# A change to a kernel

A Trainium2 kernel in raw Bass. Each change is traced through the code before it is run; then its result is given, and at the end why.

## The inputs

From the reference program:

~~~python
D_MODEL = 1024
BATCH = 1
SEQ = 512
DEPTH = 2
DEC_BATCH = 8
DEC_SEQ = 8
PAST_LEN = 4096
PAGE_SIZE = 128
POOL_WIDTH = D_MODEL // 2
POOL_WINDOWS = (2, 4, 8, 16)
POOL_GROUPS = len(POOL_WINDOWS)
POOL_GROUP_DIM = POOL_WIDTH // POOL_GROUPS
POOL_BUF = max(POOL_WINDOWS) - 1
RET_WIDTH = D_MODEL - POOL_WIDTH
RET_HEADS = 4
RET_HEAD_DIM = RET_WIDTH // RET_HEADS
RET_CHUNK = 128
ROPE_BASE = 10000.0
IN_WIDTH = POOL_WIDTH + 4 * RET_WIDTH
N_EXPERT_GROUPS = 4
EXPERTS_PER_GROUP = 4
N_EXPERTS = N_EXPERT_GROUPS * EXPERTS_PER_GROUP
EXPERT_TOP_K = 2
D_EXPERT = D_MODEL // 4
RMS_EPS = 1e-6
GN_EPS = 1e-5
kernel_name = "hybrid_pool_retention_hmoe_step"
_drawn_inputs = setup_inputs
def setup_inputs(seed: int = 0) -> dict:
    key = jax.random.key(seed)
    ks = jax.random.split(key, 20)
    f32 = jnp.float32
    nrm = lambda k, s, sc: jax.random.normal(k, s, f32) * sc
    return {
        "x_prompt": nrm(ks[0], (BATCH, SEQ, D_MODEL), 1.0),
        "x_sample": nrm(ks[1], (DEC_BATCH, DEC_SEQ, D_MODEL), 1.0),
        "cache_pool": nrm(ks[2], (DEPTH, DEC_BATCH, POOL_BUF, POOL_WIDTH), 1.0),
        "state_ret": nrm(ks[3], (DEPTH, DEC_BATCH, RET_HEADS, RET_HEAD_DIM, RET_HEAD_DIM), 0.5),
        "norm_mix": 1.0 + nrm(ks[4], (DEPTH, D_MODEL), 0.02),
        "w_in": nrm(ks[5], (DEPTH, D_MODEL, IN_WIDTH), D_MODEL ** -0.5),
        "w_pool": nrm(ks[6], (DEPTH, POOL_GROUPS, POOL_GROUP_DIM, POOL_GROUP_DIM), POOL_GROUP_DIM ** -0.5),
        "pool_scale": 1.0 + nrm(ks[7], (DEPTH, POOL_WIDTH), 0.1),
        "ret_gn": 1.0 + nrm(ks[8], (DEPTH, RET_WIDTH), 0.02),
        "w_out": nrm(ks[9], (DEPTH, D_MODEL, D_MODEL), D_MODEL ** -0.5),
        "norm_ffn": 1.0 + nrm(ks[10], (DEPTH, D_MODEL), 0.02),
        "w_router_group": nrm(ks[11], (DEPTH, D_MODEL, N_EXPERT_GROUPS), D_MODEL ** -0.5),
        "b_router_group": nrm(ks[12], (DEPTH, N_EXPERT_GROUPS), 0.01),
        "w_router_expert": nrm(ks[13], (DEPTH, D_MODEL, N_EXPERTS), D_MODEL ** -0.5),
        "b_router_expert": nrm(ks[14], (DEPTH, N_EXPERTS), 0.01),
        "w_gate": nrm(ks[15], (DEPTH, N_EXPERTS, D_MODEL, D_EXPERT), D_MODEL ** -0.5),
        "w_up": nrm(ks[16], (DEPTH, N_EXPERTS, D_MODEL, D_EXPERT), D_MODEL ** -0.5),
        "w_down": nrm(ks[17], (DEPTH, N_EXPERTS, D_EXPERT, D_MODEL), D_EXPERT ** -0.5),
        "norm_final": 1.0 + nrm(ks[18], (D_MODEL,), 0.02),
    }
def setup_inputs(seed=0):
    import zlib
    import numpy as np
    out = dict(_drawn_inputs(seed))
    spreads = {}
    factors = {'ret_gn': 3.214, 'b_router_group': 2.782, 'b_router_expert': 11.819, 'norm_final': 8.385}
    for name, (base, spread) in spreads.items():
        noise = np.random.default_rng([zlib.crc32(name.encode()), seed]).standard_normal(out[name].shape)
        drawn = base * np.exp(spread * noise) if base else spread * noise
        out[name] = __import__('jax').numpy.asarray(drawn.astype(out[name].dtype))
    for name, factor in factors.items():
        out[name] = (out[name] * factor).astype(out[name].dtype)
    return out
~~~

## The kernel

This version passes the check below. Parts that the changes do not touch are left out, as marked.

~~~python
from contextlib import ExitStack
import numpy as np
import concourse.bass as bass
from concourse import mybir
ALU = mybir.AluOpType
ACT = mybir.ActivationFunctionType
AX = mybir.AxisListType
F32 = mybir.dt.float32
F32R = mybir.dt.float32r
BF16 = mybir.dt.bfloat16
I32 = mybir.dt.int32
U32 = mybir.dt.uint32
P = 128
# ... lines 14 to 17 left out
NT = 5
# ... lines 19 to 25 left out
NE, NG, EPG = 16, 4, 4
# ... lines 27 to 49 left out
def constant_tables():
# ... lines 51 to 62 left out
        same = (i // chunk == j // chunk) & (i >= j)
        e = np.exp(-((j % chunk) + 1.0).astype(f)[:, None, :] * log_g[None, :, None])
        return np.where(same[:, None, :], e, 0).astype(f) * scale
    def row_eps(chunk):
        return EPS_GN * np.exp(-2.0 * ((p % chunk) + 1.0).astype(f)[:, None] * log_g[None])
    def kdecay(chunk):
        return np.exp((chunk - 1.0 - (p % chunk)).astype(f)[:, None] * log_g[None]) * scale
    def kdecay_sample(first):
        late = np.where(np.arange(NH) >= first, f(DECS), f(0))[None]
        return np.exp(((DECS - 1.0 - (p % DECS)).astype(f)[:, None] - late) * log_g[None]) * scale
    invc = np.zeros((NH, 16), f)
    for g, w in enumerate((2, 4, 8, 16)):
        invc[g] = 1.0 / np.minimum(w, np.arange(16) + 1)
    seq_mask = (p[:, None] // DECS == np.arange(DECB)[None]) & (p[:, None] < NSAMP)
    valid = np.ones((P, NT), f)
    valid[NSAMP:, LAST] = 0
    parts = {
        "ident": np.eye(P), "inv": np.broadcast_to(invc[None], (P, NH, 16)),
        "cos": np.cos(ang), "sin": np.sin(ang), "nsin": -np.sin(ang),
        "decay": np.stack([decay(P), decay(DECS)], 1),
        "cosT": np.concatenate([np.cos(ang)[:, :LAST]] * 2, 2).transpose(2, 1, 0),
        "sinT": np.concatenate([np.sin(ang)[:, :LAST], -np.sin(ang)[:, :LAST]], 2).transpose(2, 1, 0),
        "gneps": np.stack([row_eps(P), row_eps(DECS)], 1),
        "kdec": np.stack([kdecay(P)] + [kdecay_sample(0 if L + 1 < NL else LATE) for L in range(NL)], 1),
        "seqm": seq_mask,
        "least": np.broadcast_to(np.where(valid > 0, f(3.5), f(9))[:, :, None], (P, NT, NG)),
        "tie": np.broadcast_to(np.where(np.arange(4)[None] < np.arange(4)[:, None], np.finfo(f).tiny, f(0)), (P, 4, 4)),
        "turn": np.broadcast_to(np.arange(NT, dtype=f) * P, (P, 2 * NT, NT)),
        "nth": np.broadcast_to(np.arange(NT, dtype=f) + 1, (P, 2 * NT, NT)),
        "pair": np.stack([np.broadcast_to(p[:, None], (P, 2 * NT)), np.broadcast_to(np.arange(2 * NT) + 1, (P, 2 * NT))], 2)
        * np.tile(valid, 2)[:, :, None],
    }
    at, cols, n = {}, [], 0
    for k, a in parts.items():
        a = np.asarray(a, f).reshape(P, -1)
        at[k] = (n, n + a.shape[1])
# ... lines 99 to 105 stand in the diff
def build(nc, a, o):
    at, _, _, chunk_decay = constant_tables()
    ncst = max(v[1] for v in at.values())
    rest = (ncst - at["inv"][1]) // len(CST_AT)
    cst_cuts = [0] + [at["inv"][1] + rest * i for i in range(len(CST_AT))] + [ncst]
    ctx = ExitStack()
    with ctx:
        top = [((nc.sbuf_base + 63) // 64) * 64]
        def place(nbytes):
            off = top[0]
            top[0] += (nbytes + 31) // 32 * 32
            assert top[0] <= nc.SBUF_PARTITION_SIZE_BYTES, top[0]
            return off
        def tile(name, shape, dt=F32, off=None):
# ... lines 120 to 126 stand in the diff
        wpool = tile("wpool", [P, NH, P], off=wpool_at)
        pscale = tile("pscale", [P, NH])
        gn_at = place(4096)
        gnrow = tile("gnrow", [P, PW], off=gn_at)
        cpT = tile("cpT", [P, NH, DECB * BUF], off=gn_at + 2048)
        wr = tile("wr", [P, KC, 20])
        gcol = tile("gcol", [P, 2, NL, KC])
        rbias = tile("rbias", [P, 20])
        wring = place(4096 * SPL)
        wh = [tile(f"wh{i}", [P, PW], F32R, off=wring + 2048 * i) for i in range(SPL)]
        wl = [tile(f"wl{i}", [P, PW], F32R, off=wring + 2048 * (SPL + i)) for i in range(SPL)]
        e0 = place(24 * 1024)
        shared = place(48 * 1024)
        slot_at = [e0, shared, shared + 24 * 1024]
        wgu = [tile(f"wgu{s}", [P, KC, 2 * F], off=slot_at[s]) for s in range(3)]
        wdn = [tile(f"wdn{s}", [P, 2, D], off=slot_at[s] + 16 * 1024) for s in range(3)]
        gul = [tile(f"gul{s}", [P, KC, 2 * F], F32R, off=slot_at[s]) for s in range(3)]
        dnl = [tile(f"dnl{s}", [P, 2, D], F32R, off=slot_at[s] + 16 * 1024) for s in range(3)]
        z = tile("z", [P, NT, 4, PW], off=shared)
        x_in = tile("x_in", [P, KC, SEQ + NSAMP], off=shared)
        raw = [tile(f"raw{i}", [P, PW], off=shared + 40 * 1024 + 2048 * i) for i in range(RAW)]
        region = place(40 * 1024)
        hT = tile("hT", [P, KC, TOK], F32R, off=region)
        lT = tile("lT", [P, KC, TOK], F32R, off=region + 20 * 1024)
        xT = tile("xT", [P, KC, TOK], off=region)
        hg = [tile(f"hg{i}", [P, D], off=region + 4096 * i) for i in range(3)]
        y = [tile(f"y{i}", [P, D], off=region + 4096 * (3 + i)) for i in range(3)]
        hgTh = tile("hgTh", [P, KC, P], F32R, off=region + 4096 * 6)
        hgTl = tile("hgTl", [P, KC, P], F32R, off=region + 4096 * 7)
        act = tile("act", [P, F], off=region + 4096 * 9)
        actTh = tile("actTh", [P, 2, P], F32R, off=region + 4096 * 9 + 1024)
        actTl = tile("actTl", [P, 2, P], F32R, off=region + 4096 * 9 + 2048)
        endTh = tile("endTh", [P, 2, P], F32R, off=region + 4096)
        endTl = tile("endTl", [P, 2, P], F32R, off=region + 4096 + 1024)
        pidx = tile("pidx", [P, NT * NE], U32, off=region + 4096 * 9 + 3072)
        tidx = tile("tidx", [P, NT * NE], U32, off=region + 4096 * 9 + 3072 + 320)
        tmpf = tile("tmpf", [P, NT * NE], off=region + 4096 * 9 + 3072 + 640)
# ... lines 164 to 170 stand in the diff
        named = tile("named", [P, 2 * NT, 2 * NE], off=tab + 5760)
        turn1 = tile("turn1", [P, 2 * NT], off=tab + 7104)
        in_turn = tile("in_turn", [P, 2 * NT], off=tab + 7168)
        reached = tile("reached", [P, 2 * NT, NT], off=tab + 7232)
        hotturn = tile("hotturn", [P, 2 * NT, NT], off=tab + 7456)
        small_tab = tile("small_tab", [P, NT * NE], off=tab + 7680)
        hgT = tile("hgT", [P, KC, P], off=region + 4096 * 6)
        actT = tile("actT", [P, 2, P], off=region + 4096 * 9 + 1024)
        back = [tile(f"back{i}", [P, D], off=shared + 4096 * i) for i in range(2 * NT)]
        r12 = place(12 * 1024)
        eh = [tile(f"eh{i}", [P, 2 * PW], F32R, off=wring + 4096 * i if i < 4 else r12 + 4096 * (i - 4)) for i in range(6)]
        gdiag = tile("gdiag", [P, 2, 2, P], off=wring + 8 * 1024)
        unat = tile("unat", [P, NT, PW], off=r12)
        uT_at = place(4 * UW)
        def heads_tile(name, off):
            return tile(name, [P, NH, P], off=off)
        qT, kT = heads_tile("qT", r12), heads_tile("kT", r12 + 2048)
        scT = [heads_tile("scT0", r12 + 6144), heads_tile("scT1", gn_at + 2048)]
        kd = [heads_tile("kd0", r12 + 8192), heads_tile("kd1", e0 + 20 * 1024)]
        rt = [r12 + 8192]
        def route(name, shape, dt=F32):
            off = rt[0]
            rt[0] += (int(np.prod(shape[1:])) * (2 if dt == BF16 else 4) + 31) // 32 * 32
            assert rt[0] <= r12 + 12 * 1024
            return tile(name, shape, dt, off)
        lg = route("lg", [P, NT, 20])
        gd = route("gd", [P, NT, 4])
        gds = route("gds", [P, NT, 4])
# ... lines 199 to 205 stand in the diff
        padded = route("padded", [P, NT, EPG + NE], BF16)
        of_two = route("of_two", [P, NT, EPG + NE], BF16)
        of_four = route("of_four", [P, NT, NE], BF16)
        taken = padded[:, :, EPG:]
        picked = route("picked", [P, 2, NT, NE])
        small = route("small", [P, 16, NT])
        pgate = tile("pgate", [P, 2, NT])
        gate_end = tile("gate_end", [P, 1])
        shut = tile("shut", [P, 1])
        gidx = tile("gidx", [P, 1], U32)
        sidx = tile("sidx", [P, 1], U32)
        most_f = tile("most_f", [P, 1])
        most = tile("most", [P, 1], I32)
        ss = tile("ss", [P, NT])
        ss2 = tile("ss2", [P, NT])
        ssb = tile("ssb", [P, NT])
        rms = tile("rms", [P, NT])
        rstd = tile("rstd", [P, NT])
        bnst = tile("bnst", [P, NH, 6])
        mv = tile("mv", [P, NH, 2])
        gnrt = tile("gnrt", [P, NH])
        gnrs = tile("gnrs", [P, NH])
        gnv = tile("gnv", [P, NH])
        msq = tile("msq", [P, NT])
        eps = tile("eps", [P, 2])
        warm = tile("warm", [P, 3])
        still = tile("still", [P, P], BF16)
        s0_at = [place(4096) for i in range(2)]
        s0 = [tile(f"s0{h}", [P, DECB, P], off=(s0_at + [region + 20 * 1024, region + 24 * 1024])[h]) for h in range(NH)]
        s0_end = [tile(f"s0_end{h}", [P, DECB, P], off=s0_at[h]) for h in range(LATE)]
        kv_end = tile("kv_end", [P, 2 * LATE, P], off=region + 32 * 1024)
        s_out = [s0[2], tile("s_out3", [P, DECB, P], off=region + 32 * 1024)]
        kd_late = tile("kd_late", [P, NH - LATE, P], off=wpool_at)
        st = tile("st", [P, NH, P])
        d_at = place(4 * (TOK + 16 + 2 * UW))
# ... lines 241 to 263 left out
        ps = [twin[i // 2][:, i % 2, :] for i in range(8)]
# ... lines 265 to 272 left out
        dn_ld = [[sem(f"dn_ld{s}_{k}") for k in range(2)] for s in range(3)]
        gu3_ld = [sem(f"gu3_ld{h}") for h in range(2)]; dn3_ld = [sem(f"dn3_ld{k}") for k in range(2)]
        gat = [sem(f"gat{i}") for i in range(3)]
        early_ld = [sem("early_ld0"), sem("early_ld1")]
        xn_st = sem("xn_st"); upool_st = sem("upool_st"); st_st = sem("st_st")
        s0_st = sem("s0_st"); late_st = sem("late_st"); y_sc = [sem(f"y_sc{i}") for i in range(3)]
        out_st = sem("out_st")
        ready0 = sem("ready0"); still_set = sem("still_set"); sq_done = sem("sq_done"); rms_done = sem("rms_done"); xn_done = sem("xn_done")
        tr_done = sem("tr_done"); hi_done = sem("hi_done"); lo_done = sem("lo_done")
        whi = sem("whi"); wlo = sem("wlo"); wpe = sem("wpe"); zmm = sem("zmm")
        zfree = [sem(f"zfree{i}") for i in range(ZB)]
        xmm = sem("xmm"); xw = sem("xw"); xw_part = sem("xw_part"); z_part = sem("z_part"); z_sum = sem("z_sum"); sg_done = sem("sg_done")
        ut_done = sem("ut_done"); uT_done = sem("uT_done"); win_done = sem("win_done"); d_done = sem("d_done")
        yp_done = sem("yp_done"); phi = sem("phi"); plo = sem("plo")
        rope = sem("rope"); kd_done = sem("kd_done"); qk_tr = sem("qk_tr"); qk_ev = sem("qk_ev")
        sc_mm = sem("sc_mm"); sc_ev = sem("sc_ev"); o_mm = sem("o_mm"); kv_mm = sem("kv_mm");         st_ready = sem("st_ready"); o_ev = sem("o_ev"); o_back = sem("o_back"); gn_st = sem("gn_st"); gn_rt = sem("gn_rt")
        gn_free = sem("gn_free"); on_done = sem("on_done"); on_tr = sem("on_tr"); ohi = sem("ohi"); olo = sem("olo")
        vb_done = sem("vb_done"); skv_mm = sem("skv_mm"); s_new = sem("s_new"); s_late = sem("s_late")
        names_p = sem("names_p"); names_b = sem("names_b"); rstd_done = sem("rstd_done"); lg_mm = sem("lg_mm"); exp_out = sem("exp_out")
        xg_done = sem("xg_done")
        taken_done = sem("taken_done"); pos_mm = sem("pos_mm")
        tab_ready = sem("tab_ready"); tab_mm = sem("tab_mm"); tidx_done = sem("tidx_done"); most_done = sem("most_done")
        ghi = sem("ghi"); glo = sem("glo"); gpe = sem("gpe")
        dhi = sem("dhi"); dlo = sem("dlo"); dpe = sem("dpe")
        t_mm = sem("t_mm"); hg_hi = sem("hg_hi"); hg_lo = sem("hg_lo"); silu_done = sem("silu_done")
        act_done = sem("act_done"); at_mm = sem("at_mm"); at_hi = sem("at_hi"); at_lo = sem("at_lo")
        yA = sem("yA"); yV = sem("yV")
        comb = sem("comb"); gdiag_done = sem("gdiag_done"); sum_mm = sem("sum_mm")
        ov = [{k: sem(f"ov{L}_{k}") for k in ("ld", "g", "t", "h", "gu", "s", "a", "at", "aT", "d", "y", "sc")}
              for L in range(NL)]
        dve_chain = sem("dve_chain"); pool_chain = sem("pool_chain")
        def c(name, *shape):
            v = cst[:, at[name][0]:at[name][1]]
            if len(shape) == 1:
                return v.rearrange("p (a b) -> p a b", a=shape[0])
            if len(shape) == 2:
# ... lines 309 to 316 stand in the diff
        def heads(ap):
            return ap.rearrange("p (h d) -> p h d", h=NH)
        def q_turned(h, t):
            return qT[:, h, 0:NSAMP] if t == LAST else z[:, h, OFFS["q"], t * P:(t + 1) * P]
        def keys_there(L, t):
            return (NT + 1) * L + (NT + 1 if t == LAST else t + 1)
        def over(ap, n, dim=1):
            v = ap.unsqueeze(dim)
            shape = list(v.shape)
            shape[dim] = n
            return v.to_broadcast(shape)
        ZUSES = [len(range(b, 5 * NT, ZB)) for b in range(ZB)]
        EUSES = [len(range(s, NE, 3)) for s in range(3)]
        HI_LAST, LO_LAST = slice(SEQ, SEQ + NSAMP), slice(SEQ + NSAMP, TOK)
        def hi_cols(t):
            return HI_LAST if t == LAST else slice(t * P, (t + 1) * P)
        def lo_part(hi, lo, t):
            return (hi, LO_LAST) if t == LAST else (lo, slice(t * P, (t + 1) * P))
        def tokens(t):
            return NSAMP if t == LAST else P
        def term(t, k):
            return back[NT * k + t]
        def end_loads(L):
            return 64 * (L + 1) + (48 if L + 1 == NL else 0)
        def raw_there(eng, L, s):
            S = W_STEPS * L + s
            firsts = len(range(S % RAW, min(S + 1, KC), RAW))
            eng.wait_ge(raw_ld[S % RAW], 16 * (S // RAW + 1 + firsts))
        def mix_hi_done(L):
            return 15 * L - 2
        def mix_lo_done(L):
            return 15 * L - 1
        def ffn_hi_done(L):
            return 15 * L + KC
        def ffn_lo_done(L):
            return 15 * L + KC + 1
# ... lines 353 to 452 left out
        def _(sp):
# ... lines 454 to 532 left out
            def load_cst(i):
                cols = slice(cst_cuts[i], cst_cuts[i + 1])
                sp.dma_start(cst[:, cols], a["cst"][:, cols]).then_inc(cst_ld if i else small_ld, 16)
            def first_loads(s):
# ... lines 537 to 547 left out
                if s == CST_AT[-1] + 1:
                    late_tables(0)
                    sp.dma_start(tri[:, :], a["tri"]).then_inc(cst_ld, 16)
# ... lines 551 to 648 left out
        def _(pool):
            chain = [0]
            def link(ins):
                chain[0] += 1
                ins.then_inc(pool_chain, 1)
                pool.wait_ge(pool_chain, chain[0])
# ... lines 655 to 657 left out
            def rotate(L, t, qk):
# ... lines 659 to 661 left out
                cosb = cs.unsqueeze(1).unsqueeze(1).to_broadcast([P, NH, 2, HALF])
                pool.tensor_tensor(ropA[:, :, :, :], v, cosb, ALU.mult)
                pool.tensor_tensor(ropB[:, :, 0, :], v[:, :, 1, :], over(ns, NH), ALU.mult)
                link(pool.tensor_tensor(ropB[:, :, 1, :], v[:, :, 0, :], over(sn, NH), ALU.mult))
                last = pool.tensor_tensor(v, ropA[:, :, :, :], ropB[:, :, :, :], ALU.add)
# ... lines 667 to 671 left out
            def rotate_turned(L, h):
# ... lines 673 to 678 left out
                link(pool.tensor_tensor(v, turnA[:, :], turnB[:, :], ALU.add))
            def window(L, g):
# ... lines 681 to 684 left out
                for r in range(g + 1):
# ... lines 686 to 688 left out
                    pool.tensor_tensor(dst[:, lo:UW], src[:, lo:UW], src[:, lo - n:UW - n], ALU.add).then_inc(win_done, 1)
# ... lines 690 to 710 left out
            for L in range(NL):
# ... lines 712 to 736 left out
                for h in range(LATE, NH):
# ... lines 738 to 742 left out
                    pool.tensor_tensor(vb[h][:, :, :], over(zq(LAST, "v")[:, h * P:(h + 1) * P], DECB),
                                       c("seqm").unsqueeze(2).to_broadcast([P, DECB, P]), ALU.mult).then_inc(vb_done, 1)
                pool.wait_ge(gain_ld, 64 * L + 16)
                for half in range(2):
                    cols = slice(512 * half, 512 * half + 512)
# ... lines 748 to 757 left out
                pool.tensor_tensor(name_b[:, :, :, :], over(both[:, :, :, :].rearrange("p k t e -> p (k t) e"), 2, 2), blocks, ALU.mult).then_inc(names_b, 1)
# ... lines 759 to 802 left out
        def _(sc):
# ... lines 804 to 818 left out
            def ffn_square(L, t, half):
# ... lines 820 to 822 left out
                cols = slice(512 * half, 512 * half + 512)
# ... lines 824 to 845 left out
            def gate_diagonals():
                sc.wait_ge(gain_ld, end_loads(NL - 1))
                for j, t in enumerate(BY_PE):
                    for k in range(2):
                        if t == LAST:
                            rows = slice(NSAMP * k, NSAMP * k + NSAMP)
# ... lines 852 to 893 left out
            def gu_hi(L, e, s, n, pairs=range(4)):
                X = NE * L + e
                for p in pairs:
# ... lines 897 to 901 left out
                    if not first(e) and not (second(e) and p < 2):
                        sc.wait_ge(gpe, X * 4 + (p - 3))
                    sc.activation(gu_split(e, p)[:, :], gu_pair(wgu, wgu3, e, s, p), ACT.Copy).then_inc(ghi, 1)
            def dn_hi(L, e, s, n, ks=range(2)):
                X = NE * L + e
                for k in ks:
                    sc.wait_ge((dn3_ld if ahead(e) else dn_ld[s])[k], loaded(L, e, s, n) * 16)
                    if final(e):
                        sc.wait_ge(gpe, X * 4 + (k + 1))
                    elif first(e):
                        sc.wait_ge(gpe, (X + 1) * 4 + (k + 1))
                    else:
                        sc.wait_ge(dpe, X * 2 + (k - 1))
                    sc.activation(dn_split(e, k)[:, :], dn_chunk(wdn, wdn3, e, s, k), ACT.Copy).then_inc(dhi, 1)
            def rows_hi(L, e, halves=range(2)):
                for half in halves:
                    ks = slice(4 * half, 4 * half + 4)
                    if first(e) and half == 0:
                        sc.wait_ge(t_mm, rows_turned(L, e, 0) - 1)
                        sc.activation(hgTh[:, 0:2, :], ps[3][:, 0:2 * P].rearrange("p (k c) -> p k c", k=2), ACT.Copy).then_inc(hg_hi, 1)
                        ks = slice(2, 4)
# ... lines 923 to 937 left out
            def expert(L, e, s, n):
                X = NE * L + e
# ... lines 940 to 945 left out
                sc.wait_ge(gpe, X * 4 + 4)
# ... lines 947 to 954 left out
                sc.wait_ge(at_mm, X + 1)
# ... lines 956 to 1156 left out
        def _(pe):
# ... lines 1158 to 1179 left out
            def idle_turns(bank, n):
                for _ in range(n):
                    pe.matmul(ps[bank][:, :], still[:, :], over(still[:, :], 4), start=True, stop=True)
# ... lines 1183 to 1200 left out
            def expert(L, e, s, n):
                X = NE * L + e
                early = isinstance(e, int) and e < 2
                if early:
                    early_gu(L, e, s)
                    if not first(e):
                        pe.wait_ge(act_done, X)
                        act_t().then_inc(at_mm, 1)
                else:
                    pe.wait_ge(act_done, X)
                for p in range(2 if early else 0, 4):
# ... lines 1212 to 1214 left out
                    if p % 2 == 0:
                        pe.wait_ge(hg_lo, X * 2 + (p // 2 + 1))
                    pe.wait_ge(glo, X * 4 + (p + 1))
                    for k in (2 * p, 2 * p + 1):
                        half = slice((k % 2) * PW, (k % 2 + 1) * PW)
# ... lines 1220 to 1226 left out
                if final(e):
                    down(L, e - 1, (s + 2) % 3, 0)
                    pe.wait_ge(act_done, X + 1)
# ... lines 1230 to 1236 left out
                pe.wait_ge(act_done, X + 1)
                act_t().then_inc(at_mm, 1)
            def early_gu(L, e, s):
                X = NE * L + e
# ... lines 1241 to 1244 left out
                for k in range(4):
                    if first(e) and k == 2:
                        pe.wait_ge(hg_hi, rows_split(L, e, 0))
                    pe.wait_ge(glo, X * 4 + (k // 2 + 1))
                    pe.matmul(gu_bank(e)[:, :], hgTh[:, k, :], gu_split(e, k // 2)[:, (k % 2) * PW:(k % 2 + 1) * PW], start=(k == 0), stop=False)
                    pe.matmul(gu_bank(e)[:, :], hgTh[:, k, :], gu_half(gul, gul3, e, s, 0)[:, k, :], start=False, stop=False)
                pe.wait_ge(hg_lo, X * 2 + 1)
# ... lines 1252 to 1255 left out
            def down(L, e, s, k):
                X = NE * L + e
                if k == 0:
                    pe.wait_ge(at_lo, X + 1)
                    if not first(e) and not final(e):
                        pe.wait_ge(yA, X)
                        pe.wait_ge(yV, X)
                pe.wait_ge(dlo, X * 2 + (k + 1))
                for m in range(2):
                    cols = slice(m * 512, (m + 1) * 512)
# ... lines 1266 to 1268 left out
            def win_mm(L, s, t):
# ... lines 1270 to 1274 left out
                if g == 1 and t < LAST:
                    own = slice(t * P, (t + 1) * P)
# ... lines 1277 to 1454 left out
            for L in range(NL):
# ... lines 1456 to 1513 left out
                        back(L)
                        on_t(pe, L, 0)
                        on_t(pe, L, 1)
                    if i == 6:
                        on_t(pe, L, 2)
                        on_t(pe, L, 3)
                    if i == 7:
                        on_t(pe, L, LAST)
                for t in range(NT):
                    for i in range(2 * KC - SPL, 2 * KC - 2):
                        wout_mm(L, i, t)
                    if t >= 2:
                        logits(L, t - 2, range(0, 4))
                    wout_mm(L, 2 * KC - 2, t)
                    wout_mm(L, 2 * KC - 1, t)
                    if t in (2, 3):
                        logits(L, t - 2, range(4, KC))
                    if t:
                        ffn_rows(L, t - 1)
                logits(L, 2, range(4, KC))
                idle_turns(3, 1)
                ffn_rows(L, LAST)
                logits(L, 3, range(4))
                idle_turns(3, 1)
                logits(L, 3, range(4, KC))
                idle_turns(3, 1)
                logits(L, LAST)
                late_old(L, 2, 0)
                idle_turns(3, 2)
                pe.wait_ge(taken_done, 2 * L + 1)
                for u in range(NT):
                    pe.matmul(ps[1][:, u * NE:(NT + 1) * NE], tri[:, P:2 * P], over(taken[:, u, :], NT + 1 - u), start=(u == 0), stop=False)
                for u in range(NT):
                    last = pe.matmul(ps[1][:, u * NE:(u + 1) * NE], tri[:, 0:P], taken[:, u, :], start=False, stop=(u == NT - 1))
                last.then_inc(pos_mm, 1)
                late_new(L, 2, 0)
# ... lines 1550 to 1558 stand in the diff
                for h, n in LATE_STEPS[1:]:
                    late_old(L, h, n)
                    late_new(L, h, n)
                idle_turns(3, 1)
                pe.wait_ge(gat[0], 16 * used(L, 0, 0))
                rows_t(0, t_mm, pair=True)
                experts(pe, lambda e, s, n: expert(L, e, s, n))
                for k in range(2):
                    down(L, NE - 1, (NE - 1) % 3, k)
                idle_turns(0, 4)
                v = ov[L]
                pe.wait_ge(most_done, L + 1)
                n = pe.value_load(most[0:1, 0:1], min_val=0, max_val=2 * TOK)
                with pe.If(n > P):
                    pe.wait_ge(yA, NE * (L + 1))
                    pe.wait_ge(yV, NE * (L + 1))
                    pe.wait_ge(v["a"], 1)
                    for i in range(2 * NT):
                        last = pe.matmul(ps[2][:, 0:NT * 2 * NE], atslot[:, i, :], spread[:, i, :], start=(i == 0), stop=(i == 2 * NT - 1))
                    last.then_inc(v["t"], 1)
                    with pe.Fori(1, (NT - 1) * NE + 1) as i:
                        pe.wait_ge(v["g"], 16 * i)
                        rows_t(0, v["t"])
                        pe.wait_ge(v["h"], 2 * i)
                        pe.wait_ge(v["ld"], 32 * i)
                        for k in range(KC):
                            last = pe.matmul(ps[0][:, :], hgT[:, k, :], wgu[0][:, k, :], start=(k == 0), stop=(k == KC - 1))
                        last.then_inc(v["gu"], 1)
                        pe.wait_ge(v["a"], i + 2)
                        act_t().then_inc(v["at"], 1)
                        pe.wait_ge(v["aT"], i)
                        for m in range(2):
                            for k in range(2):
                                last = pe.matmul(ps[3 + m][:, :], actT[:, k, :], wdn[0][:, k, m * 512:(m + 1) * 512], start=(k == 0), stop=(k == 1))
                        last.then_inc(v["d"], 1)
                        pe.wait_ge(v["y"], i)
# ... lines 1595 to 1616 left out
            gated_rows(LAST, 0, True)
        def o_lo(ve, L, t):
            ve.wait_ge(ohi, NT * L + t + 1)
            low, cols = lo_part(hT, lT, t)
            ve.tensor_tensor(low[:, NH:KC, cols], heads(ps[B_ON[t % 2]][:, :])[:, :, 0:tokens(t)], hT[:, NH:KC, hi_cols(t)].bitcast(F32),
                             ALU.subtract).then_inc(olo, 1)
        def x_add(ve, L, n, t):
            m = NT * n + t
            half = (1, 0, 1)[n]
            ve.wait_ge(xmm, 15 * L + m + 1)
            v = x[0:tokens(t), t, half * 512:(half + 1) * 512]
            if t == LAST:
                ve.tensor_tensor(v, v, ps[B_W[m]][NSAMP:P, :], ALU.add).then_inc(xw_part, 1)
                ve.wait_ge(xw_part, 3 * L + n + 1)
            ve.tensor_tensor(v, v, ps[B_W[m]][0:tokens(t), :], ALU.add).then_inc(xw, 1)
        def routing(ve, L, link, gu_lo, rank_tiles):
            def col(i):
                return small[:, i, :]
            def wide(ap, n):
                return ap.unsqueeze(2).to_broadcast([P, NT, n])
            G = lg[:, :, 0:4]
            link(rank_tiles(L, slice(3, NT)))
            link(ve.tensor_tensor(ohg[:, :, :], rank[:, :, 0:4], c("least", NT), ALU.is_ge))
            group = ohg[:, :, :].unsqueeze(3).to_broadcast([P, NT, NG, EPG])
            place_in_group = rank[:, :, 4:20].rearrange("p t (g j) -> p t g j", g=NG)
            ve.scalar_tensor_tensor(out=taken.rearrange("p t (g j) -> p t g j", g=NG), in0=place_in_group, scalar=2.5, in1=group,
                                    op0=ALU.is_ge, op1=ALU.mult).then_inc(taken_done, 1)
            ve.wait_ge(taken_done, 2 * L + 1)
            link(ve.tensor_tensor(of_two[:, :, EPG:], taken, padded[:, :, EPG - 1:EPG - 1 + NE], ALU.add))
            link(ve.tensor_tensor(of_four[:, :, :], of_two[:, :, EPG:], of_two[:, :, EPG - 2:EPG - 2 + NE], ALU.add))
            for k in range(2):
                last = ve.scalar_tensor_tensor(out=both[:, k, :, :], in0=of_four[:, :, :], scalar=1.0 + k, in1=taken,
                                               op0=ALU.is_equal, op1=ALU.mult)
            last.then_inc(taken_done, 1)
            ve.wait_ge(taken_done, 2 * L + 2)
# ... lines 1652 to 1665 stand in the diff
                                        float(NO_ROW), None, ALU.add)
            last.then_inc(tidx_done, 1)
            ve.tensor_tensor(gd[:, :, :], G, wide(col(0), 4), ALU.subtract)
            link(ve.tensor_tensor(picked[:, :, :, :], both[:, :, :, :], over(lg[:, :, 4:20], 2), ALU.mult))
            link(ve.tensor_reduce(small[:, 1:3, :].rearrange("p k t -> p (k t)"), by_pick, AX.X, ALU.add))
            link(ve.tensor_tensor(col(3), col(1), col(2), ALU.max))
            link(ve.tensor_tensor(small[:, 1:3, :], small[:, 1:3, :], over(col(3), 2), ALU.subtract))
            ve.tensor_tensor(small[:, 4:6, :], small[:, 1:3, :], over(rstd[:, :], 2), ALU.mult)
            ve.tensor_tensor(gds[:, :, :], gd[:, :, :], wide(rstd[:, :], 4), ALU.mult)
            ve.tensor_copy(most[:, :], most_f[:, :]).then_inc(most_done, 1)
            ve.wait_ge(exp_out, 2 * L + 2)
            ve.tensor_reduce(col(8), gex[:, :, :], AX.X, ALU.add)
            link(ve.tensor_tensor(col(9), col(6), col(7), ALU.add))
            link(ve.tensor_tensor(col(10), col(8), col(9), ALU.mult))
            link(ve.reciprocal(col(11), col(10)))
            link(ve.tensor_tensor(pgate[:, :, :], small[:, 6:8, :], over(col(11), 2), ALU.mult))
            gu_lo(L, 0, 0, range(3))
        def later_turns(ve, v):
            def link(ins):
                ve.drain()
            one = both[:, :, :, :].rearrange("p k t e -> p (k t) e")
            link(ve.tensor_tensor(named[:, :, :].rearrange("p i (w e) -> p i w e", w=2), over(one, 2, 2),
                                  c("pair", 2 * NT).unsqueeze(3).to_broadcast([P, 2 * NT, 2, NE]), ALU.mult))
            link(ve.tensor_tensor(reached[:, :, :], place_of[:, :].unsqueeze(2).to_broadcast([P, 2 * NT, NT]), c("turn", 2 * NT), ALU.is_ge))
            link(ve.tensor_reduce(turn1[:, :], reached[:, :, :], AX.X, ALU.add))
# ... lines 1691 to 1697 stand in the diff
            ve.wait_ge(v["t"], 1)
            byslot = ps[2][:, 0:NT * 2 * NE].rearrange("p (j w e) -> p j w e", j=NT, w=2)
            rows = tmpf[:, :].rearrange("p (j e) -> p j e", j=NT)
            empty = small_tab[:, :].rearrange("p (j e) -> p j e", j=NT)
            ve.tensor_scalar(empty, byslot[:, :, 1, :], 0.0, OUT_OF_RANGE, ALU.is_equal, ALU.mult)
            link(ve.tensor_copy(rows, byslot[:, :, 0, :]))
            link(ve.scalar_tensor_tensor(out=rows, in0=byslot[:, :, 1, :], scalar=float(P), in1=rows, op0=ALU.mult, op1=ALU.add))
            link(ve.scalar_tensor_tensor(out=rows, in0=rows, scalar=-float(P), in1=empty, op0=ALU.add, op1=ALU.add))
            for turn in range(NT):
                one_turn = slice(turn * NE, (turn + 1) * NE)
                ve.tensor_copy(pidx[:, one_turn].rearrange("p (j g) -> p g j", g=NG), tmpf[:, one_turn].rearrange("p (g j) -> p g j", g=NG))
            link(ve.tensor_scalar(small_tab[:, :], tmpf[:, :], float(TOK), -float(TOK), ALU.is_ge, ALU.mult))
            for turn in range(NT):
                one_turn = slice(turn * NE, (turn + 1) * NE)
                last = ve.tensor_tensor(tidx[:, one_turn].rearrange("p (j g) -> p g j", g=NG), small_tab[:, one_turn].rearrange("p (g j) -> p g j", g=NG),
                                        tmpf[:, one_turn].rearrange("p (g j) -> p g j", g=NG), ALU.add)
            last.then_inc(v["a"], 1)
        @block.vector
        def _(ve):
            chain = [0]
            def link(ins):
                chain[0] += 1
                ins.then_inc(dve_chain, 1)
                ve.wait_ge(dve_chain, chain[0])
            def mix_lo(L, t, halves=range(2)):
                for half in halves:
                    i = 2 * t + half
                    ve.wait_ge(hi_done, mix_hi_done(L) + i + 1)
                    ks = slice(4 * half, 4 * half + 4)
                    low, cols = lo_part(hT, lT, t)
                    ve.tensor_tensor(low[:, ks, cols], tr_bank(0, i).rearrange("p (k c) -> p k c", k=4)[:, :, 0:tokens(t)],
                                     hT[:, ks, hi_cols(t)].bitcast(F32), ALU.subtract).then_inc(lo_done, 1)
            def first_lo(k):
                if k:
                    ve.wait_ge(hi_done, k + 1)
# ... lines 1733 to 1758 left out
            def bias_scale(L, tiles):
                n = tiles.stop - tiles.start
                return ve.tensor_tensor(brms[:, tiles, :], over(rbias[:, :], n), rms[:, tiles].unsqueeze(2).to_broadcast([P, n, 20]), ALU.mult)
            def rank_tiles(L, tiles):
                n = tiles.stop - tiles.start
                ve.wait_ge(lg_mm, 3 * L + (1 if tiles.stop < NT else 2))
                if tiles.stop < NT:
                    last = ve.tensor_tensor(lg[:, tiles, :], ps[0][:, 0:20 * n].rearrange("p (t n) -> p t n", n=20), brms[:, tiles, :], ALU.add)
                else:
                    ve.tensor_tensor(lg[:, 3, :], ps[1][:, 0:20], brms[:, 3, :], ALU.add)
                    ve.wait_ge(lg_mm, 3 * L + 3)
                    last = ve.tensor_tensor(lg[0:NSAMP, LAST, :], ps[7][0:NSAMP, 0:20], brms[0:NSAMP, LAST, :], ALU.add)
                link(last)
                by_four = lg[:, tiles, :].rearrange("p t (r a) -> p (t r) a", a=4)
                rows = slice(5 * tiles.start, 5 * tiles.stop)
                wide = [P, 5 * n, 4, 4]
                link(ve.tensor_tensor(duel[:, rows, :, :], by_four.unsqueeze(3).to_broadcast(wide), over(by_four, 4, 2), ALU.subtract))
                link(ve.tensor_tensor(duel[:, rows, :, :], duel[:, rows, :, :], over(c("tie", 4), 5 * n), ALU.is_ge))
                return ve.tensor_reduce(rank[:, tiles, :].rearrange("p t (r a) -> p (t r) a", a=4), duel[:, rows, :, :], AX.X, ALU.add)
# ... lines 1778 to 1798 left out
            def gu_lo(L, e, s, pairs=range(4)):
                for p in pairs:
# ... lines 1801 to 1806 left out
            def rows_lo(L, e):
                for half in range(2):
                    ks = slice(4 * half, 4 * half + 4)
                    if first(e) and half == 0:
# ... lines 1811 to 1813 left out
                        ks = slice(2, 4)
# ... lines 1815 to 1824 left out
            def expert(L, e, s, n):
                X = NE * L + e
# ... lines 1827 to 1833 left out
                ve.wait_ge(silu_done, X + 1)
# ... lines 1835 to 1842 left out
                ve.wait_ge(at_hi, X + 1)
# ... lines 1844 to 1862 left out
            def z_last(L, g):
# ... lines 1864 to 1866 left out
                ve.scalar_tensor_tensor(out=dst, in0=ps[m % ZB][NSAMP:P, :], scalar=rstd[0:NSAMP, LAST:NT], in1=dst,
                                        op0=ALU.mult, op1=ALU.add).then_inc(zfree[m % ZB] if g < 4 else z_sum, 1)
# ... lines 1869 to 1889 left out
            def first_term(L, t):
                n = tokens(t)
                return ve.scalar_tensor_tensor(out=back[t][0:n, :], in0=back[t][0:n, :], scalar=pgate[0:n, 0, t:t + 1], in1=x[0:n, t, :],
                                               op0=ALU.mult, op1=ALU.add)
# ... lines 1894 to 1896 left out
            def late_sum(L, t, first_done, cols=slice(0, D)):
# ... lines 1898 to 1900 left out
                ve.scalar_tensor_tensor(out=x[0:n, t, cols], in0=term(t, 1)[0:n, cols], scalar=pgate[0:n, 1, t:t + 1], in1=back[t][0:n, cols],
                                        op0=ALU.mult, op1=ALU.add).then_inc(comb, 1)
# ... lines 1903 to 1908 left out
            def group_stats(L, t):
# ... lines 1910 to 1919 left out
                ve.scalar_tensor_tensor(out=gnv[:, :], in0=c("gneps", 2)[:, int(t == LAST), :], scalar=msq[:, t:t + 1], in1=mv[:, :, 1],
                                        op0=ALU.mult, op1=ALU.add).then_inc(gn_st, 1)
            def state(L, t):
# ... lines 1923 to 1925 left out
                for h in range(NH):
                    if t == 0:
                        last = ve.tensor_copy(st[:, h, :], ps[B_KV][:, h * P:(h + 1) * P])
                    else:
                        last = ve.scalar_tensor_tensor(out=st[:, h, :], in0=st[:, h, :], scalar=float(chunk_decay[0][h]),
                                                       in1=ps[B_KV][:, h * P:(h + 1) * P], op0=ALU.mult, op1=ALU.add)
# ... lines 1932 to 1945 left out
            def sample_state(L, h):
                ve.wait_ge(skv_mm, 6 * L + 4 + h + 1)
                for n in range(2):
                    v = s0_end[h][:, 4 * n:4 * n + 4, :]
                    last = ve.scalar_tensor_tensor(out=v, in0=v, scalar=float(chunk_decay[1][h]),
                                                   in1=ps[B_END[L][h][n]][:, :].rearrange("p (b e) -> p b e", b=4), op0=ALU.mult, op1=ALU.add)
                last.then_inc(s_new, 1)
            ve.wait_ge(ready0, 4)
            for L in range(NL):
                if L:
# ... lines 1956 to 1960 left out
                    for half in range(2):
                        late_sum(L - 1, 0, 1, slice(512 * half, 512 * half + 512))
# ... lines 1963 to 2039 left out
                ve.tensor_tensor(wr[:, :, :], wr[:, :, :], gcol[:, 1, L, :].unsqueeze(2).to_broadcast([P, KC, 20]), ALU.mult)
# ... lines 2041 to 2054 left out
                link(bias_scale(L, slice(0, 3)))
                ffn_rows(L, LAST)
                rank_tiles(L, slice(0, 3))
                ffn_scale(L, LAST)
                link(bias_scale(L, slice(3, NT)))
# ... lines 2060 to 2090 left out
def kernel(**inputs):
# ... lines 2092 to 2096 left out
    _, cst, tri, _ = constant_tables()
    host = {k: np.ascontiguousarray(inputs[k]) for k in _INS}
    host.update(cst=cst, tri=tri.astype(ml_dtypes.bfloat16))
    in_turn = [g * EPG + j for j in range(EPG) for g in range(NG)]
    for k in ("w_gate", "w_up", "w_down"):
        host[k] = np.ascontiguousarray(host[k][:, in_turn])
# ... lines 2103 to 2105 left out
    rows = np.concatenate([host["x_prompt"].reshape(SEQ, D), host["x_sample"].reshape(NSAMP, D)])
# ... lines 2107 to 2111 left out
    router = np.concatenate([host.pop("w_router_group"), host.pop("w_router_expert")], axis=2)
    host["w_router"] = np.ascontiguousarray(router.reshape(NL, KC, P, 20).transpose(0, 2, 1, 3))
    host["b_router"] = np.concatenate([host.pop("b_router_group"), host.pop("b_router_expert")], axis=1)
    host["state_ret"] = np.ascontiguousarray(host["state_ret"].transpose(0, 2, 3, 1, 4))
    host["gate_up"] = np.ascontiguousarray(np.concatenate(by_row, axis=4))
# ... lines 2117 to 2126 left out
~~~

## The check

Each version is built for the chip and then run in the instruction-level simulator with its race detector on. The run must end, and the outputs must be finite and agree with the reference within bounds. A version can fail by a data race, a semaphore race, a deadlock, NaN or inf, wrong values, a read of memory that it has not written, or a refusal by the build. The simulator fills memory that was never written with NaN and refuses most reads of bytes that still belong to an earlier tile.

## Change 1, to the kernel above

~~~diff
--- before.py
+++ after.py
@@ -99,7 +99,7 @@
         n += a.shape[1]
         cols.append(a)
     block = np.stack([P * (np.arange(2 * NT) % NT) - NO_ROW, P * np.arange(2 * NT) - NO_ROW], 1)
-    tri = np.concatenate([-1.0 * (p[:, None] >= p[None, :]), np.ones((P, P)), np.tile(np.repeat(p, 2), (P, 1)),
+    tri = np.concatenate([-1.0 * (p[:, None] >= p[None, :]), np.ones((P, P)), np.tile(p, (P, 1)),
                           np.tile(np.repeat(block.reshape(-1), NE), (P, 1))], 1)
     chunk = np.exp(f(P) * log_g), np.exp(f(DECS) * log_g)
     return at, np.concatenate(cols, 1).astype(f), tri.astype(f), chunk
@@ -120,7 +120,7 @@
             size = int(np.prod(shape[1:])) * (2 if dt == BF16 else 4)
             return nc.alloc_sbuf_tensor_at(name, shape, dt, offset=place(size) if off is None else off)
         cst = tile("cst", [P, ncst])
-        tri = tile("tri", [P, 4 * P + 4 * NT * NE], BF16)
+        tri = tile("tri", [P, 3 * P + 4 * NT * NE], BF16)
         x = tile("x", [P, NT, D])
         gain = tile("gain", [P, D])
         wpool_at = place(2048)
@@ -164,7 +164,7 @@
         rowidx = tile("rowidx", [P, 2, NE], U32)
         tab = region + 4096 * 3
         atslot = tile("atslot", [P, 2 * NT, P], BF16, off=tab)
-        slot_of = tile("slot_of", [P, NT, P, 2], BF16, off=tab)
+        slot_of = tile("slot_of", [P, 2 * NT, P], BF16, off=tab)
         name_p = tile("name_p", [P, 2 * NT, NE], BF16, off=tab + 2560)
         name_b = tile("name_b", [P, 2 * NT, 2, NE], BF16, off=tab + 2560 + 320)
         spread = tile("spread", [P, 2 * NT, NT * 2 * NE], BF16, off=tab + 2560)
@@ -199,7 +199,6 @@
         brms = route("brms", [P, NT, 20])
         place_of = route("place_of", [P, 2 * NT])
         gex = route("gex", [P, NT, 4])
-        place_b = route("place_b", [P, NT, 2], BF16)
         ohg = route("ohg", [P, NT, 4])
         rank = route("rank", [P, NT, 20])
         both = route("both", [P, 2, NT, NE], BF16)
@@ -309,8 +308,8 @@
                 return v.rearrange("p (a b c) -> p a b c", a=shape[0], b=shape[1])
             return v
         ident = c("ident")
-        slots = tri[:, 2 * P:4 * P].rearrange("p (s i) -> p s i", i=2)
-        blocks = tri[:, 4 * P:].rearrange("p (i w e) -> p i w e", i=2 * NT, w=2)
+        slots = tri[:, 2 * P:3 * P]
+        blocks = tri[:, 3 * P:].rearrange("p (i w e) -> p i w e", i=2 * NT, w=2)
         OFFS = {"q": 0, "k": 1, "v": 2, "g": 3}
         def zq(t, name):
             return z[:, t, OFFS[name], :]
@@ -1550,9 +1549,8 @@
                 pe.wait_ge(names_p, L + 1)
                 pe.wait_ge(names_b, 2 * L + 1)
                 for i in range(2 * NT):
-                    if i in (0, 6):
-                        pe.wait_ge(tab_ready, 2 * L + (i == 6) + 1)
-                    hot = slot_of[:, i // 2, :, i % 2]
+                    pe.wait_ge(tab_ready, 2 * NT * L + i + 1)
+                    hot = slot_of[:, i, :]
                     pe.matmul(ps[2][:, 0:2 * NE], hot, over(name_p[:, i, :], 2), start=(i == 0), stop=False)
                     last = pe.matmul(ps[2][:, 0:2 * NE], hot, name_b[:, i, :, :], start=False, stop=(i == 2 * NT - 1))
                 last.then_inc(tab_mm, 1)
@@ -1652,14 +1650,11 @@
             ve.wait_ge(pos_mm, L + 1)
             link(ve.tensor_tensor(picked[:, :, :, :], both[:, :, :, :], over(ps[1][:, 0:NT * NE].rearrange("p (t e) -> p t e", t=NT), 2), ALU.mult))
             by_pick = picked[:, :, :, :].rearrange("p k t e -> p (k t) e")
-            with nc.allow_low_precision(reason="whole numbers: exact below 256, and none above 127 comes below 128"):
-                link(ve.tensor_reduce(place_b[:, :, :].rearrange("p i j -> p (i j)"), by_pick, AX.X, ALU.add))
-            for pairs in (slice(0, 3), slice(3, NT)):
-                n = pairs.stop - pairs.start
-                ve.tensor_tensor(slot_of[:, pairs, :, :], over(slots, n), over(place_b[:, pairs, :], P, 2), ALU.is_equal).then_inc(tab_ready, 1)
+            link(ve.tensor_reduce(place_of[:, :], by_pick, AX.X, ALU.add))
+            for i in range(2 * NT):
+                ve.tensor_scalar(slot_of[:, i, :], slots, place_of[:, i:i + 1], None, ALU.is_equal).then_inc(tab_ready, 1)
             ve.tensor_reduce(col(0), G, AX.X, ALU.max)
             ve.tensor_reduce(most_f[:, :], ps[1][:, NT * NE:(NT + 1) * NE], AX.X, ALU.max)
-            link(ve.tensor_reduce(place_of[:, :], by_pick, AX.X, ALU.add))
             ve.wait_ge(tab_mm, L + 1)
             for w in range(2):
                 last = ve.tensor_scalar(rowidx[:, w, :].rearrange("p (j g) -> p g j", g=NG), ps[2][:, w * NE:(w + 1) * NE].rearrange("p (g j) -> p g j", g=NG),
@@ -1691,7 +1686,7 @@
             link(ve.tensor_scalar(in_turn[:, :], turn1[:, :], -float(P), float(P), ALU.mult, ALU.add))
             link(ve.tensor_tensor(in_turn[:, :], in_turn[:, :], place_of[:, :], ALU.add))
             link(ve.tensor_tensor(hotturn[:, :, :], turn1[:, :].unsqueeze(2).to_broadcast([P, 2 * NT, NT]), c("nth", 2 * NT), ALU.is_equal))
-            ve.tensor_tensor(atslot[:, :, :], over(slots[:, :, 0], 2 * NT), in_turn[:, :].unsqueeze(2).to_broadcast([P, 2 * NT, P]), ALU.is_equal)
+            ve.tensor_tensor(atslot[:, :, :], over(slots, 2 * NT), in_turn[:, :].unsqueeze(2).to_broadcast([P, 2 * NT, P]), ALU.is_equal)
             ve.tensor_tensor(spread[:, :, :].rearrange("p i (j w) -> p i j w", j=NT),
                              hotturn[:, :, :].unsqueeze(3).to_broadcast([P, 2 * NT, NT, 2 * NE]), over(named[:, :, :], NT, 2),
                              ALU.mult).then_inc(v["a"], 1)
~~~

### Trace

1. Hunks in order.
 - `constant_tables`: the third block of `tri` goes from `np.tile(np.repeat(p, 2), (P, 1))`, 256 columns, to `np.tile(p, (P, 1))`, 128.
 - `tri` tile: `4 * P` becomes `3 * P`.
 - `slot_of`: `[P, NT, P, 2]` becomes `[P, 2 * NT, P]`, BF16, at `tab`.
 - `place_b` leaves the `route` list, so later `route` tiles move.
 - `slots` and `blocks` take new columns.
 - PE: ten waits on `tab_ready`, and `hot = slot_of[:, i, :]`.
 - Vector: one fp32 reduce into `place_of`, ten `tensor_scalar` instructions, ten increments; the later reduce is removed.
 - `later_turns`: `over(slots, 2 * NT)` replaces `over(slots[:, :, 0], 2 * NT)`.

2. Do the table columns agree? The host array has 128 + 128 + 128 + 20·16 = 704 columns. The tile has 3·128 + 4·5·16 = 704. `blocks = tri[:, 3 * P:]` is 320 wide, which is i=10, w=2, e=16. The PE's `tri[:, 0:P]` and `tri[:, P:2 * P]` do not move. `dma_start(tri[:, :], a["tri"])` copies the whole table; the declaration of the DRAM tensor is left out. The printed widths match.

3. Does `slot_of` keep its bytes and its order? Both shapes are 1280 BF16, 2560 bytes, ending where `name_p` begins at `tab + 2560`. Formerly column i compared with `place_b[:, i//2, i%2]`, flat index i; now it compares with `place_of[:, i:i + 1]`. `by_pick` is ordered `(k t)`, also 0 to 9. The mapping is the same. As PE weights, `hot` is now a contiguous [128, 128].

4. Are the operands legal and written? `slots` is BF16 in SBUF, the pointer scalar is fp32 [P, 1] in SBUF, and the output is BF16 in SBUF. The Trainium skill's page on Vector scalar operands says each [P, 1] operand is read at its own dtype and converted to fp32. Slots 0 to 127 are exact in BF16, and places are whole numbers in fp32. The output is 0 or 1. The reduce now writes fp32, so the removed low-precision guard is not needed.

5. Is the scalar read stale? `link(ve.tensor_reduce(place_of[:, :], by_pick, AX.X, ALU.add))` increments `dve_chain` and waits for it before the first `tensor_scalar`. That wait closes the read-after-write. The ten writes go to disjoint rows of `slot_of`.

6. Semaphore values: in layer 0, increments 1 to 10; the PE waits for 1 at i=0, 6 at i=5 and 10 at i=9. In layer 1 it waits for 11 at i=0, 16 at i=5 and 20 at i=9. All increments come from the Vector queue, strict FIFO, so value 6 means that row 5 is done. The printed code has no other wait on `tab_ready`. Nothing in the ten `tensor_scalar` instructions depends on the PE beyond `pos_mm`, so no cycle arises.

7. Does moving the `place_of` write clash with an earlier reader? Its readers are the new `tensor_scalar` instructions and `later_turns`, all on Vector. The next layer's write follows them on that queue, with many chain waits between. The bytes at `tab` are refilled in `later_turns` only after `ve.wait_ge(tab_mm, L + 1)` has passed, and `slot_of` is still written after `pos_mm`. This part is ordered.

8. What does removing `place_b` move? `route` starts at r12+8192, and every size is rounded up to 32 bytes. `lg` 416, `gd` 96, `gds` 96, `brms` 416, `place_of` 64, `gex` 96: sum 1184. Before, `place_b` 32 gave 1216, then `ohg` 96, `rank` 416, `both` 320 gave 2048. Therefore `padded` stood at r12+10240. Now it stands at r12+10208. The end shrinks from 3616 to 3584 bytes, so the assertion holds.

9. What else lives below r12+10240? `kd0` is `heads_tile("kd0", r12 + 8192)`, 4·128·4 = 2048 bytes, ending at r12+10240. `unat` is [P, 5, 512] fp32 at r12, 10240 bytes, with the same end. Formerly `padded` began exactly where both stop. Now its first 32 bytes are the last eight floats of each, `kd0[:, 3, 120:128]` and `unat[:, 4, 504:512]`.

10. Does `padded` have contents that must survive? Its row is EPG + NE = 20 wide, and `taken = padded[:, :, EPG:]` is the only part that the printed routing writes. Columns 0 to 3 are padding. `of_two[:, :, EPG:]` is `taken` plus `padded[:, :, EPG - 1:EPG - 1 + NE]`, so column 3 is read and must be zero. No printed line writes that zero; the writer is in left-out lines. If it is set once before the layers, `kd0` overwrites it in every layer before routing. If it is set anew after the keys are done in each layer, it survives. Of the two, setting it once is suggested by the old offset, precisely past both sharing tiles, and by the absence of a refill in `routing`; the unseen writer remains undecided.

11. What would a lost zero do? For t=0, `padded[:, 0, 3]` is bytes 6 and 7 of the tile, the upper half of float 1, which is `kd0[:, 3, 121]` or `unat[:, 4, 505]`: a finite BF16 number. Take a token of tile 0 that has expert 0. `of_two` for expert 0 becomes 1 + garbage, and `of_four` carries that value to experts 0 and 2. The test `of_four == 1.0 + k` then matches neither 1 nor 2. `both` misses picks; their products give logit 0 and place 0 and no name, so token and expert lists and gates are wrong. All of it stays finite. Without expert 0, `of_four[0]` is garbage but `taken` masks it, while expert 2, if taken, is still lost.

12. Do the other moved tiles matter? `of_two` moves from r12+10464 to r12+10432, above r12+10240, so its zeros at columns 2 and 3 stay clear of `kd0` and `unat`. `ohg`, `rank` and `both` were already inside the shared range, and routing writes them before reading them. Only `padded` crosses the boundary.

13. Is `later_turns` sound? `over(slots, 2 * NT)` is [P, 10, 128], and `in_turn` broadcasts to the same shape. `slots` now has unit step there. This place closes.

14. Weighing: semaphores, shapes, dtypes and the order of `place_of` all close on printed lines. The exposed place is `padded`, 32 bytes lower, under the tails of `kd0` and `unat`. With a single initial zeroing the first layer's routing would already read bytes last written by `kd0`. With a refill per layer, the change would pass. The exact old boundary tips the forecast to wrong values, with considerable doubt because the zeroing is not printed.

Verdict before the run: it gives wrong values (chance of passing: 45 in 100).

### Result

The version failed with a data race.

~~~text
RaceCondition: Single-core race (core 0)
READ(small_155) without proper synchronization with prior op WRITE(small_155) which is DVE instruction #282, but this READ is only synchronized with DVE instructions through #281.
Prior Instruction I-8586 : DVE TensorReduce out=[dt.float32@small_155_set:[[80, 128], [1, 5]]] in=[dt.float32@lg_142_set:[[100, 128], [20, 5], [1, 4]]] op=AluOpType.max axis=AxisListType.X 
Current Instruction I-8591 : DVE TensorTensor out=[dt.float32@gd_143_set:[[20, 128], [1, 20]]] in=[dt.float32@lg_142_set:[[100, 128], [20, 5], [1, 4]], dt.float32@small_155_set:[[80, 128], [1, 5], [0, 4]]] op=AluOpType.subtract 
~~~

## Trying a fix

The message names two Vector instructions. The maximum reduce of `lg`, DVE #282, writes `col(0)` of `small`; the subtract into `gd` reads it, synchronized only through #281. After the reduces of `col(0)` and `most_f`, the kernel formerly linked the reduce into `place_of`. The change moved that reduce, with its link, ahead of `slot_of`. `tab_mm` follows the ten slot instructions, not these reduces, and nothing printed waits on `tidx_done` before the subtract. A repair needs a completion wait between: linking the `most_f` reduce covers both in queue order and also the later copy to `most`. Step 10's separate hazard is mended too: without `place_b`, `padded` starts 32 bytes inside `kd0` and `unat`, and its zeros are likely set only once. Pinning the route offset keeps it clear of both.

~~~diff
--- before.py
+++ after.py
@@ -203,4 +203,5 @@
         rank = route("rank", [P, NT, 20])
         both = route("both", [P, 2, NT, NE], BF16)
+        rt[0] = r12 + 10 * 1024
         padded = route("padded", [P, NT, EPG + NE], BF16)
         of_two = route("of_two", [P, NT, EPG + NE], BF16)
@@ -1655,5 +1656,5 @@
                 ve.tensor_scalar(slot_of[:, i, :], slots, place_of[:, i:i + 1], None, ALU.is_equal).then_inc(tab_ready, 1)
             ve.tensor_reduce(col(0), G, AX.X, ALU.max)
-            ve.tensor_reduce(most_f[:, :], ps[1][:, NT * NE:(NT + 1) * NE], AX.X, ALU.max)
+            link(ve.tensor_reduce(most_f[:, :], ps[1][:, NT * NE:(NT + 1) * NE], AX.X, ALU.max))
             ve.wait_ge(tab_mm, L + 1)
             for w in range(2):
~~~

The new link waits until both reduces have completed, so the subtract reads a settled `col(0)`. Routing again makes as many chain increments as before the change, and the wait depends on no other engine. The pinned offset puts `padded` back at r12+10240, past `kd0` and `unat`, and the route list ends at 3616 of 4096 bytes. The remaining risk is an unprinted user of `tab_ready` or `place_b`, which seems small. Chance of passing: 90 in 100.

The patched version passed the check.

The run confirms that the linked `most_f` reduce cures the race for the check; the patched version was not run on a chip. The ten-instruction form stays. Vector now waits for that reduce before the `tab_mm` wait; linking the `col(0)` reduce itself would also serve. The pinned offset was tested by no run alone and gives back the 32 bytes freed. "its zeros are likely set only once" guesses at left-out lines.

## Why change 1 failed

The rule that decides the case comes from the message: a read needs a synchronisation that reaches its own engine's prior write, and queue order alone does not supply it. Before the change, the `dve_chain` wait of the linked reduce into `place_of`, on an in-order queue, also covered the unlinked writes in front of it.

The Trainium skill's Vector engine page agrees that DRAIN does not make a same-engine read-after-write safe, yet it measured that one intervening Vector op removes the stale read. Three intervene here, so chip harm is unlikely; this was not run.

On a chip. Only the checker objects to this; by the code and the pages no harm to the result on a chip follows (not run).

The trace in hindsight. The deciding false statement is in step 14, that the semaphores "all close on printed lines"; steps 1 and 7 are true but stop short. Step 14's "With a refill per layer, the change would pass" is false as well, because the race on `col(0)` does not depend on how `padded` is filled. Step 1 noted "the later reduce is removed", but no step listed what its `link` protected. Step 7 asked about `place_of` and the bytes at `tab`, for which "This part is ordered" holds; step 14 then let everything but `padded` close. No step visited `col(0)`. The hunk shows the deleted linked reduce directly after the `col(0)` and `most_f` reduces, and the printed kernel has the `gd` subtraction after `tidx_done`. Following step 6's count, `tab_mm` reaches back only to the tenth `tab_ready`, before `col(0)`.

Steps 8 and 9 recount correctly. But steps 10, 11 and 14 leaned on an unprinted single zeroing, inferred from the old offset. The failing run showed a race and not the forecast wrong values, and the patched version pins `padded` to its old place, so neither printed run shows the lower placement to be a fault.

To carry over. When a change moves a linked Vector instruction, list every earlier unlinked write on that queue that its wait covered, and check that each one's reader still has a wait or an explicit drain that reaches it; a wait on another engine proves, about this queue, only what that engine had waited for, directly or through other engines.
